# Two-layer trunk with grouped-query and windowed attention and gated merge

A Trainium2 kernel in Tile, and a series of changes to it. Each change is traced through the code, then its result is given.

The kernel runs two layers over 528 tokens, with features on the partitions, and forms each projection on TensorE from float32r high and low parts of weights and activations. Most weight chunks stream through the tags raw, whi and wlo; most other tiles share the tags of the pool slots, each with a fixed number of slots. `product` calls `tick()` after each span, and two `Side` queues use those ticks to place global attention and windowed attention between the projections. ScalarE and VectorE empty the PSUM banks, apply softmax, gates and the inverse root mean square in `rbc`, and GPSIMD does powers and some subtractions. Dependency tracking orders the accesses of each tile, slot releases order the tiles of one tag, and `tc.issue_after` adds order on one engine.

## The inputs

The reference program's inputs, by name, type and shape:

~~~text
x: float32 [1, 512, 1024]
meta_tokens: float32 [16, 1024]
norm_g: float32 [2, 1024]
w_in: float32 [2, 1024, 5376]
q_norm_g: float32 [2, 64]
k_norm_g: float32 [2, 64]
na_rpb: float32 [2, 8, 15, 31]
w_o_attn: float32 [2, 512, 1024]
w_o_na: float32 [2, 512, 1024]
w_out: float32 [2, 1024, 1024]
final_norm_g: float32 [1024]
~~~

## The kernel

This version passes the check below. Parts that the changes do not touch are left out, as marked.

~~~python
from collections import deque
from contextlib import ExitStack
import numpy as np
import concourse.bass as bass
import concourse.tile as tile
from concourse import mybir
from concourse.masks import make_identity
from concourse._compat import with_exitstack
F32 = mybir.dt.float32
F32R = mybir.dt.float32r
I32 = mybir.dt.int32
AF = mybir.ActivationFunctionType
ALU = mybir.AluOpType
AX = mybir.AxisListType
P = 128
D = 1024
KT = 8
GW, GH = 64, 8
NREAL = GW * GH
NMETA = 16
NTOK = NREAL + NMETA
HALF = NTOK // 2
NKEY = NTOK + 2 * NMETA
LAST = NTOK - P
HD = 64
EPS = 1e-6
NEG = -1e30
DEPTH = 2
GQA_AT = ({"scores": (0, 2), "transposes": (3, 4), "meta": 5, "sums": (5, 7)},
          {"scores": (0, 1), "transposes": (3, 6), "meta": 6, "sums": (5, 7)})
NA_AT = ({"stages": (0, 2, 5, 5, 5, 7), "values": (3, 4, 6)},
         {"stages": (0, 2, 4, 5, 5, 7), "values": (3, 4, 5)})
NORM_AT = ({"tokens": (1, 4, 6), "squares": (2, 2, 2, 3, 2), "heads": (2, 3, 5, 7, 6), "values": (1, 4)},
           {"tokens": (1, 3, 5), "squares": (2, 2, 2, 3, 2), "heads": (2, 3, 5, 7, 6), "values": (1, 4)})
GQA_AT_TICK, NA_AT_TICK = (0, 0), (1, 1)
QA, KA, VA, ZA, QB, KB, VB, ZB, GA, GB = 0, 4, 5, 6, 10, 14, 18, 22, 26, 34
WOA, WOB, WOUT = 42, 46, 50
NCHUNK = 58
LAG = 3
BLK = ((0, 0, 208), (208, 64, 272), (480, 208, 272), (752, 352, 208))
BLK_META = (176, 112, 112, 176)
def _window_index():
    key = list(range(192)) + [-1] * 16 + list(range(192, 320)) + [-1] * 16 + list(range(320, 512)) + [-1] * 16
    idx = np.empty((P, 960), np.int64)
    for b, (base, k0, n) in enumerate(BLK):
# ... lines 46 to 58 left out
def _rope_tables():
    p = np.arange(NREAL)
    row = np.concatenate([(p % GH), np.zeros(NMETA)]).astype(np.float32)
    col = np.concatenate([(p // GH), np.zeros(NMETA)]).astype(np.float32)
    inv = (np.float32(10000.0) ** (-np.arange(0, 32, 2, dtype=np.float32) / np.float32(32))).astype(np.float32)
    ar, ac = row[:, None] * inv[None], col[:, None] * inv[None]
    ang = np.concatenate([ar, ar, ac, ac], axis=-1).astype(np.float32)
    cos, sin = np.cos(ang).T, np.sin(ang).T
    sign = np.where(np.arange(HD) % 32 < 16, -1.0, 1.0).astype(np.float32)[:, None]
    return (np.ascontiguousarray(np.concatenate([cos, cos])).astype(np.float32),
            np.ascontiguousarray(np.concatenate([sin * sign, sin * sign])).astype(np.float32))
@with_exitstack
def trunk_kernel(ctx: ExitStack, tc: tile.TileContext, xT, w, gn, gf, bias, rope, out):
    nc = tc.nc
    PS = bass.MemoryType.PSUM
    cpool = ctx.enter_context(tc.tile_pool(name="cpool", bufs=1))
    slots = ctx.enter_context(tc.tile_pool(name="slots", bufs=1))
    tiny = ctx.enter_context(tc.tile_pool(name="tiny", bufs=2))
    dpool = ctx.enter_context(tc.tile_pool(name="dpool", bufs=1, space=bass.MemoryType.DRAM))
    ps_p = ctx.enter_context(tc.tile_pool(name="ps_p", bufs=2, space=PS))
    ps_s = ctx.enter_context(tc.tile_pool(name="ps_s", bufs=1, space=PS))
    ps_t = ctx.enter_context(tc.tile_pool(name="ps_t", bufs=2, space=PS))
    ps_a = ctx.enter_context(tc.tile_pool(name="ps_a", bufs=1, space=PS))
    BUFS = {"h": 16, "M": 16, "O": 8, "K": 4, "T": 2, "R": 2, "B": 9, "E": 6, "G": 8, "KB": 4, "KR": 2, "raw": 3, "whi": 4, "wlo": 4}
    def slot(tag, name, dt=F32):
        return slots.tile([P, NKEY if tag in ("KB", "KR") else NTOK], dt, tag=tag, bufs=BUFS[tag], name=name)
    def bank(pool, name, tag):
        return pool.tile([P, 512], F32, tag=tag, name=name)
    def transposed(ps, src, n=P):
        nc.tensor.transpose(ps, src, ident[:n, :n])
    zero = cpool.tile([P, P], F32, name="zero")
    nc.vector.memset(zero, 0.0)
    warm = bank(ps_t, "warm", "tp")
    with tc.high_priority():
        for _ in range(10):
            nc.tensor.matmul(warm[:, :P], zero, zero, start=True, stop=True)
    gains = cpool.tile([P, DEPTH * KT + KT + 2 * DEPTH], F32, name="gains")
    nc.scalar.dma_start(gains, gn)
    one = cpool.tile([P, 1], F32, name="one")
    nc.vector.memset(one, 1.0)
    nc.scalar.activation(one, one, AF.Exp)
    minus_half = cpool.tile([P, 1], F32, name="minus_half")
    nc.vector.memset(minus_half, -0.5)
    ident = cpool.tile([P, P], F32, name="ident")
    make_identity(nc, ident)
    means = cpool.tile([P, 52], F32, name="means")
    nc.vector.memset(means, 0.0)
    nc.vector.memset(means[:, 50:52], 1.0 / D)
# ... lines 107 to 109 left out
    means_r = cpool.tile([P, 52], F32R, name="means_r")
# ... lines 111 to 116 left out
    for kind, (cols, n, dt) in {"ga": (256, 1, F32R), "na": (512, 1, F32R), "mm": (NMETA, 1, F32R), "pm": (32, 1, F32)}.items():
        padded[kind] = deque(cpool.tile([P, cols], dt, name=f"{kind}{i}") for i in range(n))
        for t in padded[kind]:
            nc.gpsimd.memset(t.bitcast(F32) if dt is F32R else t, 0.0)
    def pad_tile(kind):
        padded[kind].rotate(1)
        return padded[kind][0]
    x1d = dpool.tile([NREAL, D], F32, name="x1d")
    def rows(hh):
        return slice(HD * hh, HD * hh + HD), slice(HD - HD * hh, P - HD * hh)
    split_at = {}
    def split(hi, lo, src):
        with tc.high_priority():
            split_at["hi"] = nc.scalar.copy(hi, src)
            split_at["any"] = nc.vector.tensor_sub(lo, src, hi.bitcast(F32))
    def newton(out, x, tmp):
        nc.vector.scalar_tensor_tensor(tmp, out, -0.5, out, op0=ALU.mult, op1=ALU.mult)
        nc.vector.tensor_mul(tmp, tmp, x)
        return nc.vector.scalar_tensor_tensor(out, tmp, 1.5, out, op0=ALU.add, op1=ALU.mult)
    def rsqrt(out, x):
        with tc.high_priority():
            e = minus_half.unsqueeze(2) if len(x.shape) == 3 else minus_half
            return nc.gpsimd.tensor_tensor(out, x, e.to_broadcast(list(x.shape)), op=ALU.pow)
    order = []
    for l in range(DEPTH):
        cols = [QA, QA + 1, QA + 2, QA + 3, KA, VA]
        for j in range(4):
            cols += [KB + j, QB + j, VB + j, ZB + j, ZA + j]
        order += [(l, c, i) for c in cols for i in range(2)]
        if l == 0:
            order = order[1:2] + order[3:]
        for gate, wo in ((GB, WOB), (GA, WOA)):
            for m in range(8 + LAG):
                order += [(l, gate + m, 0), (l, gate + m, 1)] if m < 8 else []
# ... lines 151 to 154 left out
    def in_turn(dst, src):
        with ExitStack() as held:
            if "load" in split_at:
                held.enter_context(tc.issue_after(split_at["load"].ins))
            split_at["load"] = nc.sync.dma_start(dst, src)
    def weights(l, c, half, ahead=3):
        for l_, c_, i in order[len(ready):place[l, c, half] + ahead]:
            name = f"{l_}_{c_}_{i}"
            raw = slots.tile([P, 4 * P], F32, tag="raw", bufs=BUFS["raw"], name="raw" + name)
            nc.sync.dma_start(raw, w[l_, c_][:, 4 * P * i:4 * P * (i + 1)])
            hi, lo = (slots.tile([P, 4 * P], F32R, tag=tag, bufs=BUFS[tag], name=tag + name) for tag in ("whi", "wlo"))
            cast = nc.scalar.copy(hi, raw)
            sub = nc.gpsimd.tensor_sub(lo, raw, hi.bitcast(F32))
            split_at["weights"] = cast.ins, sub.ins
            ready.append((hi, lo))
        return ready[place[l, c, half]]
    LOAD = ["KR", "KR", "bias", "bias", "KB", "T", "T", "raw"]
    KEEP = ["K"] * 4 + ["KB"] * 3 + ["R"] + ["O"] * 8
    last_raw, last_w = {}, {}
    def last_load(us):
        for u in us:
            tag = LOAD[u % KT]
            t = slots.tile([P, 960 if tag == "bias" else 4 * P], F32, tag=tag, bufs=2 if tag == "bias" else BUFS[tag],
                           name=f"rawl{u}") if tag in ("raw", "bias") else slot(tag, f"rawl{u}")
            last_raw[u] = t[:, :4 * P]
            in_turn(last_raw[u], w[DEPTH - 1, WOUT + u % KT][:, 4 * P * (u // KT):4 * P * (u // KT + 1)])
    def last_split(us):
        for u in us:
            hi, lo = (slot(tag, f"wl{u}{tag}", F32R)[:, :4 * P] for tag in ("h", KEEP[u]))
            cast = nc.scalar.copy(hi, last_raw[u])
            sub = nc.gpsimd.tensor_sub(lo, last_raw[u], hi.bitcast(F32))
            split_at["weights"] = cast.ins, sub.ins
            last_w[u] = hi, lo
    l = 0
    class Side:
        def __init__(self, phases):
            self.phases, self.now, self.todo, self.due, self.every = phases, 0, deque(), {}, None
        def tick(self):
            self.now += 1
            if self.every:
                self.every()
            for part in self.due.pop(self.now, ()):
                part()
            if self.todo and self.now % 4 == self.phases[l] and self.todo[0][0]():
                for after, part in self.todo.popleft()[1]():
                    if after == 0:
                        part()
                    else:
                        self.due.setdefault(self.now + after, []).append(part)
        def later(self, after, part):
            self.due.setdefault(self.now + after, []).append(part)
        def finish(self):
            while self.todo or self.due:
                self.tick()
    side_na, side_gqa = Side(NA_AT_TICK), Side(GQA_AT_TICK)
    def tick():
        side_na.tick()
        side_gqa.tick()
    def product(l, c, rhs, full, halves=(0, 1), name="pp", spans=None):
        ws = [weights(l, c, i) for i in halves]
        n = 4 * len(ws)
        for a, b in spans or (((0, HALF), (HALF, NTOK)) if full else ((0, NREAL),)):
            ps = bank(ps_p, f"{name}{l}_{c}_{a}", "pp")[:, :b - a]
            for i in range(n):
                wh, wl = (t[:, P * (i % 4):P * (i % 4 + 1)] for t in ws[i // 4])
                rh, rl = rhs[i]
                nc.tensor.matmul(ps, wh, rh[:, a:b], start=i == 0, stop=False)
                nc.tensor.matmul(ps, wh, rl[:, a:b], start=False, stop=False)
                nc.tensor.matmul(ps, wl, rh[:, a:b], start=False, stop=i == n - 1)
                if not full and i == 3 and n == 8:
                    tick()
            with tc.high_priority():
                yield ps, a, b
            tick()
    h_last = {}
    def normed(l, k, x, n):
        hi, lo = slot("h", f"hh{l}_{k}", F32R), slot("h", f"hl{l}_{k}", F32R)
        h_last["hi"] = nc.scalar.mul(hi[:, :n], x, g_in[l][:, k:k + 1])
        h_last["lo"] = nc.vector.scalar_tensor_tensor(lo[:, :n], x, g_in[l][:, k:k + 1], hi[:, :n].bitcast(F32),
                                                      op0=ALU.mult, op1=ALU.subtract)
        return hi, lo
    def squared(first, x, n, name):
        sq = slot("R" if first else "G", f"sq{name}")
        h_last["square"] = nc.scalar.activation(sq[:, :n], x, AF.Square)
        return sq
    def add_squares(ss, x, n, name, eng):
        sq = squared(ss is None, x, n, name)
        if ss is None:
            return sq
        eng.tensor_add(ss[:, :n], ss[:, :n], sq[:, :n])
        return ss
    def token_tiles(n):
        return [P * t for t in range(4)] + ([LAST] if n > NREAL else [])
    def split_squares(ss, n, name, tag="G"):
        sh, sl = slot(tag, f"ssh{name}", F32R), slot(tag, f"ssl{name}", F32R)
        split(sh[:, :n], sl[:, :n], ss[:, :n])
        return sh, sl
    def inverse_rms(ss, n, name):
        tt = token_tiles(n)
        k = len(tt)
        sh, sl = ss
        ps = bank(ps_t, f"ms{name}", "tp")
        for t, a in enumerate(tt):
            for i, v in enumerate((sh, sl)):
                nc.tensor.matmul(ps[:, 2 * t:2 * t + 2], v[:, a:a + P], mean_d, start=i == 0, stop=i == 1)
        mx = tiny.tile([P, 5], F32, tag="mx", name=f"mx{name}")
        rx = tiny.tile([P, 5], F32, tag="rx", name=f"rx{name}")
        with tc.high_priority():
            nc.vector.tensor_scalar_add(mx[:, :k], ps[:, :2 * k].rearrange("p (t i) -> p t i", i=2)[:, :, 0], EPS)
        return mx, rx, rsqrt(rx[:, :k], mx[:, :k])
    pieces, xs, h, done = {}, [], [], [None, None]
    def in_order(part):
        with ExitStack() as held:
            for ins in done:
                if ins is not None:
                    held.enter_context(tc.issue_after(ins))
            part()
    def piece(c, i):
        raw = slot("K", f"rawp{c}_{i}")[:, :2 * P]
        hi, lo = (slot("O", f"w{'hl'[v]}p{c}_{i}", F32R)[:, :2 * P] for v in range(2))
        nc.sync.dma_start(raw, w[0, c][:, 2 * P * i:2 * P * (i + 1)])
        done[0] = nc.scalar.copy(hi, raw).ins
        done[1] = nc.gpsimd.tensor_sub(lo, raw, hi.bitcast(F32)).ins
        pieces[c, i] = hi, lo
    def half(c):
        weights(0, c, 1, 1)
        done[:] = split_at["weights"]
    def feature(k):
        xs.append(slot("M", f"x0_{k}"))
        nc.sync.dma_start(xs[k], xT[k])
        h.append(normed(0, k, xs[k], NTOK))
        done[0] = h_last["hi"].ins
# ... lines 287 to 289 left out
    def input_squares(ks):
        return [squared(k == 0, xs[k], NTOK, f"0_{k}") for k in ks]
    def sum_up(sqs):
        for sq in sqs:
            nc.vector.tensor_add(total["ss"], total["ss"], sq)
# ... lines 295 to 304 left out
    for c, ps in ((QA, [bank(ps_p, f"pp0_{QA}_{a}", "pp")[:, :HALF] for a, _ in ends]),
                  (QA + 1, ps_s.tile([P, 2, 512], F32, tag="S", name=f"pp0_{QA + 1}"))):
# ... lines 307 to 314 left out
    for l in range(DEPTH):
        last = l == DEPTH - 1
        full = not last
        N = NTOK if full else NREAL
        def project(c, full=full, l=l):
            return first[c] if l == 0 and c in first else product(l, c, h, full)
        cos, sin = slot("B", f"cos{l}"), slot("B", f"sin{l}")
        nc.sync.dma_start(cos, rope[0])
        nc.sync.dma_start(sin, rope[1])
        mps = ps_s.tile([P, 2, 512], F32, tag="S", name=f"mh{l}")
        def sum_squares(j, n, qh, ql):
            for i, (a, b) in enumerate(((0, HALF), (HALF, n))):
                for v in (qh, ql):
                    nc.tensor.matmul(mps[:10, i, :b - a], sel_h[j], v[:, a:b], start=j == 0 and v is qh,
                                     stop=j == 4 and v is ql, skip_group_check=True)
        def rotated(c, g, full, name):
            n, j = NTOK if full else NREAL, c - QA
            q, sq = slot("E", f"{name}{l}_{c}"), slot("G", f"{name}s{l}_{c}")
            qh, ql = slot("G", f"{name}h{l}_{c}", F32R), slot("G", f"{name}l{l}_{c}", F32R)
            for ps, a, b in project(c, full):
                nc.scalar.mul(q[:, a:b], ps, g)
                nc.scalar.activation(qh[:, a:b], ps, AF.Square)
                evac["last"] = nc.scalar.activation(sq[:, a:b], ps, AF.Square)
            with tc.high_priority():
                evac["low"] = nc.vector.tensor_sub(ql[:, :n], sq[:, :n], qh[:, :n].bitcast(F32))
            side_gqa.later(NORM_AT[l]["squares"][j], lambda: sum_squares(j, n, qh, ql))
            def rotate():
                sh = slot("G", f"{name}r{l}_{c}")
                nc.vector.stream_shuffle(sh[:, :n], q[:, :n], [(i + 16) % 32 for i in range(32)])
                nc.vector.tensor_mul(sh[:, :n], sh[:, :n], sin[:, :n])
                nc.vector.tensor_mul(q[:, :n], q[:, :n], cos[:, :n])
                nc.vector.tensor_add(q[:, :n], q[:, :n], sh[:, :n])
            return q, rotate
        evac = {}
        up, down = slice(0, HD), slice(HD, P)
        def halves_of(tag, name, x, n, eng):
            hi = slot(tag, name, F32R)
            nc.scalar.copy(hi[:, :n], x[:, :n])
            lo = x.bitcast(F32R)
            eng.tensor_sub(lo[:, :n], x[:, :n], hi[:, :n].bitcast(F32))
            return hi, lo
        def move(dst, d, src, s, n):
            nc.sync.dma_start(dst[d, :n].bitcast(F32), src[s, :n].bitcast(F32))
        def stack_q(tag, name, q, n, eng):
            hi, lo = halves_of(tag, name + "b", q, n, eng)
            first = slot(tag, name + "a", F32R)
            move(first, up, hi, up, n)
            move(first, down, lo, up, n)
            move(hi, up, lo, down, n)
            return first, hi
        def stack_k(tag, name, k, n, eng):
            both = []
            for i, t in enumerate(halves_of(tag, name + "h0", k, n, eng)):
                pair = [slot(tag, f"{name}{'hl'[i]}{hh}", F32R) if hh or i else t for hh in range(2)]
                for hh in (1, 0):
                    for to in (up, down):
                        if pair[hh] is not t or to is down:
                            move(pair[hh], to, t, (up, down)[hh], n)
                both.append(pair)
            return list(zip(*both))
        def stack_soon(tag, name, k, n):
            pairs = []
            for hh, r in enumerate((up, down)):
                kh, kl = slot(tag, f"{name}h{hh}", F32R), slot(tag, f"{name}l{hh}", F32R)
                for to in (up, down):
                    if hh and to is up:
                        continue
                    nc.scalar.copy(kh[to, :n], k[r, :n])
                    nc.vector.tensor_sub(kl[to, :n], k[r, :n], kh[to, :n].bitcast(F32))
                    if hh:
                        move(kh, up, kh, down, n)
                        move(kl, up, kl, down, n)
                pairs.append((kh, kl))
            return pairs
        def score(ps, q, k, qs, ks):
            nc.tensor.matmul(ps, q[:, qs], k[0][:, ks], start=True, stop=False)
            nc.tensor.matmul(ps, q[:, qs], k[1][:, ks], start=False, stop=True)
        rbc = slot("R", f"rbc{l}")
        st = {}
        def norm_split():
            st["ss"] = split_squares(total["ss"], NTOK, f"{l}")
        def norm_root():
            st["mx"], st["rx"], st["root"] = inverse_rms(st["ss"], NTOK, f"{l}")
        def meta_columns():
            with tc.issue_after(st["root"].ins):
                for j in range(4):
                    nc.gpsimd.tensor_copy(qmeta[:, j], qs[j][:, NREAL:])
        def norm_spread():
            ps = bank(ps_t, f"rb{l}", "tp")
            for t in range(4):
                nc.tensor.transpose(ps[:, P * t:P * (t + 1)], st["rx"][:, t:t + 1].to_broadcast([P, P]), ident)
            nc.scalar.copy(rbc[:, :NREAL], ps)
            ps = bank(ps_t, f"rbm{l}", "tp")
            nc.tensor.transpose(ps[:, :P], st["rx"][:, 4:5].to_broadcast([P, P]), ident)
            nc.scalar.copy(rbc[:, NREAL:], ps[:, P - NMETA:P])
        Q2, qmeta = [None] * 8, tiny.tile([P, 4, NMETA], F32, tag="qmt", bufs=1, name=f"qmt{l}")
        def stack_pair(j):
            with tc.issue_after(evac["last"].ins):
                Q2[2 * j:2 * j + 2] = stack_q("M", f"Q2{l}_{j}", qs[j], NREAL, nc.vector)
        qs, turn = [], None
        for j in range(4):
            q, rotate = rotated(QA + j, g_q[l], full, "q")
            qs.append(q)
            with tc.issue_after(evac["low"].ins):
                if l == 0 and j < 2:
                    sum_up(late[j])
                if l == 0 and j == 0:
                    turn = rotate
                    with tc.issue_after(evac["last"].ins):
                        late.append(input_squares((7,)))
                else:
                    if turn:
                        turn()
                    turn = None
                    rotate()
            if j > 1:
                stack_pair(j - 2)
            if j == 0:
                for after, part in zip(NORM_AT[l]["tokens"], (norm_split, norm_root, norm_spread)):
                    side_gqa.later(after, part)
                if full:
                    side_gqa.later(5, meta_columns)
        k, rotate = rotated(KA, g_k[l], True, "k")
        rotate()
        stack_pair(2)
        def pair_factors(t, c, n, name):
            f = slot("G", f"pf{name}{l}") if n > 1 else tiny.tile([P, P], F32, tag="pf", bufs=1, name=f"pf{name}{l}")
            f = f[:, :P * n].rearrange("p (n h d) -> p n h d", n=n, h=2)
            nc.vector.tensor_copy(f, st["r3"][:, t, c].rearrange("p t (n h) -> p (t n) h", h=2).unsqueeze(3)
                                  .to_broadcast([P, n, 2, HD]))
            return f.rearrange("p n h d -> p n (h d)")
        def head_means():
            st["msb"] = slot("G", f"msb{l}")
            nc.scalar.copy(st["msb"][:10].rearrange("p (i t) -> p i t", i=2), mps[:10, :, :HALF])
        def head_roots():
            ps = bank(ps_a, f"mt{l}", "avn")
            for t, a in enumerate(token_tiles(NTOK)):
                nc.tensor.transpose(ps[:, 10 * t:10 * t + 10], st["msb"][:10, a:a + P], ident[:10, :10])
            mh = tiny.tile([P, 50], F32, tag="mh", bufs=1, name=f"mh{l}")
            rh = tiny.tile([P, 50], F32, tag="rh", bufs=1, name=f"rh{l}")
# ... lines 455 to 460 left out
            tm = tiny.tile([P, 5, 8], F32, tag="tmh", bufs=1, name=f"tmh{l}")
# ... lines 462 to 467 left out
            st["r8"] = tiny.tile([P, 4, 8], F32, tag="r8", name=f"r8_{l}")
            nc.vector.tensor_scalar_mul(st["r8"], r[:, 0:4], 0.125)
        def keys_scaled():
            ps = bank(ps_t, f"rk{l}", "tp")
            for t in range(4):
                nc.tensor.transpose(ps[:, P * t:P * (t + 1)], st["fk"][:, t], ident)
            nc.vector.tensor_mul(k[:, :NREAL], k[:, :NREAL], ps)
            ps = bank(ps_t, f"rkm{l}", "tp")
            nc.tensor.transpose(ps[:, :P], st["fm"][:, 0], ident)
            nc.vector.tensor_mul(k[:, NREAL:], k[:, NREAL:], ps[:, P - NMETA:P])
            KA2.extend(stack_soon("K", f"KA{l}", k, NTOK))
        def meta_queries():
            ps = bank(ps_t, f"rqm{l}", "tp")
            qm = tiny.tile([P, 4, NMETA], F32, tag="qm", bufs=1, name=f"qm{l}")
            f = pair_factors(slice(4, 5), slice(0, 8), 4, "q")
            for j in range(4):
                nc.tensor.transpose(ps[:, P * j:P * (j + 1)], f[:, j], ident)
            nc.vector.tensor_mul(qm, qmeta, ps.rearrange("p (j t) -> p j t", j=4)[:, :, P - NMETA:])
            t = tiny.tile([P, 2, 2, 32], F32R, tag="Q2m", bufs=1, name=f"Q2m{l}")
            for hh in range(2):
                r, o = rows(hh)
                src = qm[r].rearrange("p (v j) t -> p v (j t)", v=2)
                nc.vector.tensor_copy(t[r, :, hh], src)
                nc.vector.tensor_sub(t[o, :, hh], src, t[r, :, hh].bitcast(F32))
            Q2m.extend(t[:, v].rearrange("p h t -> p (h t)") for v in range(2))
        KA2, Q2m, started = [], [], []
        for after, part in zip(NORM_AT[l]["heads"], (head_means, head_roots, keys_scaled, meta_queries,
                                                  lambda: started.append(1))):
            if full or part is not meta_queries:
                side_gqa.later(after, part)
        def scaled(tag, c, name, full):
            t = slot(tag, name)
            for ps, a, b in project(c, full):
                evac["v"] = nc.vector.tensor_mul(t[:, a:b], ps, rbc[:, a:b])
            return t
        def values(v, out, tiles, name):
            n = tiles[0][2]
            ps = bank(ps_t, f"vt{name}", "tp")
# ... lines 506 to 515 left out
        v = scaled("E", VA, f"va{l}", True)
        with tc.issue_after(evac["v"].ins):
            stack_pair(3)
        VA2 = tiny.tile([P, 5, 2, 2, HD], F32R, tag="VA2", bufs=1, name=f"VA2{l}")
        side_gqa.later(NORM_AT[l]["values"][0], lambda v=v, VA2=VA2: values(v, VA2, [(t, P * t, P) for t in range(4)], f"a{l}"))
        side_gqa.later(NORM_AT[l]["values"][1], lambda v=v, VA2=VA2: values(v, VA2, [(4, NTOK - 32, 32)], f"am{l}"))
        def silu_gate(tag, c, name):
            t, th = slot(tag, name), slot(tag, name + "t")
            for ps, a, b in project(c):
                nc.vector.scalar_tensor_tensor(t[:, a:b], ps, 0.5, rbc[:, a:b], op0=ALU.mult, op1=ALU.mult)
                nc.scalar.activation(th[:, a:b], t[:, a:b], AF.Tanh)
            nc.vector.scalar_tensor_tensor(t[:, :N], th[:, :N], 1.0, t[:, :N], op0=ALU.add, op1=ALU.mult)
            return t
        def combine(tag, o, hh, av, c0, n):
            r, q = rows(hh)
            t = slot(tag, f"cmb{nc.next_id()}")
            nc.scalar.copy(t[r, :n], av[q, :n])
            nc.vector.tensor_add(o[r, c0:c0 + n], av[r, :n], t[r, :n])
        def gated(tag, o, gate, name):
            hi, lo = slot(tag, name + "h", F32R), slot(tag, name + "l", F32R)
            nc.vector.tensor_mul(o[:, :N], o[:, :N], gate[:, :N])
            split(hi[:, :N], lo[:, :N], o[:, :N])
            return hi, lo
        def rows2(v):
            return v.rearrange("p s d -> p (s d)")
        def split_down(t, tp, rows, a, b):
            with tc.high_priority():
                nc.scalar.copy(t[:rows, a:b], tp)
                nc.vector.tensor_sub(t[rows:2 * rows, a:b], tp, t[:rows, a:b].bitcast(F32))
        zgate, oa, o_t = {}, [None] * 4, {}
        def softmax(q, qs, kv, n, scale, name):
            S = ps_s.tile([P, 2, 512], F32, tag="S", name=f"S{name}")
            for i in range(2):
                score(S[:n, i, :HALF], q, KA2[kv], qs, slice(HALF * i, HALF * (i + 1)))
            st = tiny.tile([P, 4], F32, tag="st", bufs=6, name=f"st{name}")
            p = slot("M", f"P{name}")
            with tc.high_priority():
                nc.vector.tensor_reduce(st[:n, 0:1], S[:n, :, :HALF], axis=AX.XY, op=ALU.max, negate=True)
                nc.vector.tensor_scalar_mul(st[:n, 1:2], st[:n, 0:1], scale)
                nc.scalar.activation(p[:n].rearrange("p (i k) -> p i k", i=2), S[:n, :, :HALF], AF.Exp,
                                     bias=st[:n, 1:2], scale=scale, accum_out=st[:n, 2:3])
            nc.vector.reciprocal(st[:n, 3:4], st[:n, 2:3])
            nc.vector.tensor_scalar_mul(p[:n], p[:n], st[:n, 3:4])
            return p
        def global_unit(kv, parts, n, name, done):
            width = n * len(parts)
            per = min(4, 512 // width)
            c = {"p": [], "t": []}
            def scores(i):
                q, qs, scale = parts[i]
                c["p"].append(softmax(q, qs, kv, n, scale, f"{name}_{i}"))
            def transposes(kt):
                tp = bank(ps_t, f"pt{name}_{kt}", "tp")
                for i in range(per):
                    for t, p in enumerate(c["p"]):
                        o = width * i + n * t
                        transposed(tp[:, o:o + n], p[:n, P * (kt + i):P * (kt + i + 1)], n)
                th, tl = slot("G", f"pth{name}_{kt}", F32R), slot("G", f"ptl{name}_{kt}", F32R)
                split(th[:, :width * per], tl[:, :width * per], tp[:, :width * per])
                for i in range(per):
                    for v in (th, tl):
                        c["t"].append((VA2[:, kt + i, kv], v[:, width * i:width * (i + 1)]))
            def meta_transposes():
                tp = bank(ps_t, f"ptm{name}", "tp")
                for t, p in enumerate(c["p"]):
                    transposed(tp[:32, n * t:n * t + n], p[:n, NTOK - 32:NTOK], n)
                tm = pad_tile("ga")
                split_down(tm, tp[:32, :width], 32, 0, width)
                c["t"].append((VA2[:, 4, kv], tm[:, :width]))
            def sums(first, last):
                if first == 0:
                    c["av"] = bank(ps_a, f"av{name}", "avg")[:, :width]
                for i in range(first, last):
                    nc.tensor.matmul(c["av"], rows2(c["t"][i][0]), c["t"][i][1], start=i == 0, stop=i == 8)
                if last == 9:
                    done(c["av"])
            steps = [(at, lambda i=i: scores(i)) for i, at in zip(range(len(parts)), GQA_AT[l]["scores"])]
            n_t = 4 // per
            for i, (at, then) in enumerate(zip(GQA_AT[l]["transposes"][:n_t], GQA_AT[l]["sums"][-n_t:])):
                steps.append((at, lambda kt=per * i: transposes(kt)))
                f = 2 * per * (i + 1)
                steps.append((then, lambda a=2 * per * i, b=f + (f == 8): sums(a, b)))
            steps.append((GQA_AT[l]["meta"], meta_transposes))
            return sorted(steps, key=lambda x: x[0])
        def meta_done(kv, av):
            t = slot("G", f"cmb{nc.next_id()}")
            for hh in range(2):
                r, q = rows(hh)
                nc.scalar.copy(t[r, :2 * NMETA], av[q, 2 * NMETA * hh:2 * NMETA * (hh + 1)])
            for hh in range(2):
                r, q = rows(hh)
                for jj in range(2):
                    c = 2 * NMETA * hh + NMETA * jj
                    nc.vector.tensor_add(o_t[2 * kv + jj][r, NREAL:], av[r, c:c + NMETA], t[r, NMETA * jj:NMETA * (jj + 1)])
        def unit_done(hd, i, av):
            j, hh = hd // 2, hd % 2
            if j not in o_t:
                o_t[j] = slot("T", f"oa{l}_{j}")
            combine("G", o_t[j], hh, av, 256 * i, 256)
            if hh == 1 and i == 1:
                oa[j] = gated("O", o_t[j], zgate[j], f"oa{l}_{j}")
        def start_meta(kv):
            for j in (2 * kv, 2 * kv + 1):
                if j not in o_t:
                    o_t[j] = slot("T", f"oa{l}_{j}")
            return global_unit(kv, [(Q2m[kv], slice(0, 64), 0.125)], 64, f"m{l}_{kv}", lambda av: meta_done(kv, av))
        def start_unit(hd, i):
            parts = [(Q2[hd], slice(P * t, P * (t + 1)), st["r8"][:, t, hd:hd + 1]) for t in (2 * i, 2 * i + 1)]
            return global_unit(hd // 4, parts, P, f"{l}_{hd}_{i}", lambda av: unit_done(hd, i, av))
        for hd in range(8):
            if full and hd % 4 == 1:
                side_gqa.todo.append((lambda started=started: started, lambda kv=hd // 4: start_meta(kv)))
            for i in range(2):
                ok = (lambda started=started: started) if (hd % 2, i) != (1, 1) else (lambda j=hd // 2: j in zgate)
                side_gqa.todo.append((ok, lambda hd=hd, i=i: start_unit(hd, i)))
        ob, kvq, zb = [None] * 4, {}, {}
        def windowed_head(hd):
            j, hh, nm = hd // 2, hd % 2, f"{l}_{hd}"
            c = {}
            def prepare():
                c["bias"] = slots.tile([P, 960], F32, tag="bias", bufs=2, name=f"bias{nm}")
                nc.sync.dma_start(c["bias"], bias[l, hd])
                c["k"], c["q"] = kvq[j]["k2"][hh], kvq[j]["q2"][hh]
            def scores():
                S = ps_s.tile([P, 2, 512], F32, tag="S", name=f"Sb{nm}")
                st = tiny.tile([P, 3, 4], F32, tag="stb", bufs=3, name=f"stb{nm}")
# ... lines 642 to 658 left out
                if full:
                    ps = bank(ps_t, f"sm{nm}", "tp")[:NMETA, :NMETA]
                    score(ps, c["q"], c["k"], slice(NREAL, NTOK), slice(NKEY - NMETA, NKEY))
                    sm = tiny.tile([NMETA, 4], F32, tag="sm", name=f"smt{nm}")
# ... lines 663 to 684 left out
            def transposes2():
                pb = c["p"]
                tp = bank(ps_t, f"tb{nm}", "tp")
                transposed(tp[:, 0:P], pb[2][:, 144:272])
                transposed(tp[:, P:2 * P], pb[3][:, 0:P])
                transposed(tp[:64, 2 * P:3 * P], pb[0][:, 0:64])
                transposed(tp[:64, 3 * P:4 * P], pb[3][:, P:P + 64])
                c["b"] = bh, bl = slot("B", f"tbh{nm}", F32R), slot("B", f"tbl{nm}", F32R)
                split(bh[:, :256], bl[:, :256], tp[:, :256])
                split_down(bh, tp[:64, 256:512], 64, 256, 512)
            def transposes3():
                pb = c["p"]
                tp = bank(ps_t, f"tc{nm}", "tp")
                for b in range(4):
                    transposed(tp[:32, P * b:P * (b + 1)], pb[b][:, BLK_META[b]:BLK_META[b] + 32])
                c["m"] = pad_tile("na")
                split_down(c["m"], tp[:32], 32, 0, 512)
            def sums():
                VB2, o = kvq[j]["v2"], kvq[j]["o"]
                av = bank(ps_a, f"avb{nm}", "avn")
                seq = [(0, c["m"], 0, 0, 512)]
                for t in c["a"]:
                    seq += [(1, t, 0, 0, 256), (2, t, 256, 128, 384)]
                bh, bl = c["b"]
                seq += [(4, bh, 256, 0, 128), (5, bh, 384, 384, 512), (3, bh, 0, 256, 512), (3, bl, 0, 256, 512)]
                for i, (u, t, c0, a, b) in enumerate(seq):
                    nc.tensor.matmul(av[:, a:b], rows2(VB2[:, u, hh]), t[:, c0:c0 + b - a], start=i == 0,
                                     stop=i == len(seq) - 1, skip_group_check=True)
                combine("B", o, hh, av, 0, NREAL)
                if full:
                    av = bank(ps_t, f"avbm{nm}", "tp")
                    nc.tensor.matmul(av[:, :NMETA], rows2(VB2[:, 0, hh]), c["mt"], start=True, stop=True)
                    combine("B", o, hh, av[:, :NMETA], NREAL, NMETA)
                if hh == 1:
                    ob[j] = gated("M", o, zb[j], f"ob{l}_{j}")
            return prepare, scores, transposes1, transposes2, transposes3, sums
        stacks = {"next": 0, "scored": 0}
        def stack_next():
            c = kvq.get(stacks["next"], {})
            j = stacks["next"]
            if "k_done" in c and "k2" not in c and stacks["scored"] >= 2 * j:
                c["k2"] = stack_k("KB", f"KB{l}_{j}", c["k"], NKEY, nc.gpsimd)
            elif "q_done" in c and "k2" in c:
                c["q2"] = stack_q("B", f"QB{l}_{j}", c["q"], N, nc.gpsimd)
                stacks["next"] += 1
        side_na.every = stack_next
        def window_values(j, i):
            vb = kvq[j]["v"]
            if i == 0:
                kvq[j]["v2"] = tiny.tile([P, 6, 2, 2, HD], F32R, tag="VB2", bufs=1, name=f"VB2{l}_{j}")
                kvq[j]["o"] = slot("B", f"ob{l}_{j}")
            tiles = ([(1, 64, P), (2, 192, P), (3, 320, P)], [(4, 0, 64), (5, 448, 64)], [(0, NTOK - 32, 32)])[i]
            values(vb, kvq[j]["v2"], tiles, f"{'bcd'[i]}{l}_{j}")
        def start_head(hd):
            steps = list(zip(NA_AT[l]["stages"], windowed_head(hd)))
            if hd % 2 == 0:
                steps += [(at, lambda i=i: window_values(hd // 2, i)) for i, at in enumerate(NA_AT[l]["values"])]
            return sorted(steps, key=lambda x: x[0])
        for hd in range(8):
            side_na.todo.append((lambda j=hd // 2: "v" in kvq.get(j, {}) and "q2" in kvq[j], lambda hd=hd: start_head(hd)))
        for j in range(4):
# ... lines 746 to 758 left out
            for ps, a, b in project(QB + j):
                nc.vector.scalar_tensor_tensor(qb[:, a:b], ps, 0.125, rbc[:, a:b], op0=ALU.mult, op1=ALU.mult)
            kvq[j]["q_done"] = True
            kvq[j]["v"] = scaled("E", VB + j, f"vb{l}_{j}", True)
            zb[j] = silu_gate("E", ZB + j, f"zb{l}_{j}")
            zgate[j] = silu_gate("E", ZA + j, f"za{l}_{j}")
        def merge_gate(c, m):
            t = slot("E", f"mg{l}_{c}_{m}")
            for ps, a, b in project(c + m):
                nc.vector.tensor_mul(t[:, a:b], ps, rbc[:, a:b])
                nc.scalar.activation(t[:, a:b], t[:, a:b], AF.Tanh, scale=0.5)
            return t
        def merge_half(m, t, c, br, out, spans=None):
            for ps, a, b in product(l, c + m // 2, br, full, (m % 2,), f"y{m % 2}", spans):
                nc.vector.scalar_tensor_tensor(out[:, a:b], t[:, a:b], 1.0, ps, op0=ALU.add, op1=ALU.mult)
                yield a, b
        mb, gates = [], {}
        for m in range(8 + LAG):
            if m < 8:
                gates[m] = merge_gate(GB, m)
            if m == LAG - 1:
                side_na.finish()
            if m >= LAG:
                mb.append(slot("B", f"mb{l}_{m - LAG}"))
                for _ in merge_half(m - LAG, gates[m - LAG], WOB, ob, mb[m - LAG]):
                    pass
        mixed = []
        for m in range(8 + LAG):
            if m < 8:
                gates[m] = merge_gate(GA, m)
            if m == LAG - 1:
                side_gqa.finish()
            if m >= LAG:
                ma = slot("G", f"ma{l}_{m - LAG}")
                hi, lo = slot("M", f"mxh{l}_{m}", F32R), slot("M", f"mxl{l}_{m}", F32R)
                end = m == 7 + LAG
                for a, b in merge_half(m - LAG, gates[m - LAG], WOA, oa, ma):
                    if (end and full) or b == N:
                        a = a if end else 0
                        nc.vector.tensor_add(ma[:, a:b], ma[:, a:b], mb[m - LAG][:, a:b])
                        split(hi[:, a:b], lo[:, a:b], ma[:, a:b])
                mixed.append((hi, lo))
                if last and m > 7:
                    last_split(((0, 1, 2), (3, 4, 5), (6, 7))[m - 8])
            if last and m == 4:
                last_load(range(KT))
        if last:
            break
        h, total["ss"], xr = [], None, []
        for m in range(8):
            while len(xr) < min(8, m + 3):
                xr.append(slot("G", f"xr{l}_{len(xr)}"))
                nc.sync.dma_start(xr[-1], xT[len(xr) - 1])
            x = xr[m]
# ... lines 813 to 835 left out
    sums = tiny.tile([P, 50], F32, tag="mh", bufs=1, name="sums")
# ... lines 837 to 865 left out
def kernel(x, meta_tokens, norm_g, w_in, q_norm_g, k_norm_g, na_rpb, w_o_attn, w_o_na, w_out, final_norm_g):
# ... lines 867 to 893 left out
    for name, a in ins.items():
        a = np.ascontiguousarray(a)
        arrays[f"in_{name}_dram"] = a
        aps[name] = nc.dram_tensor(f"in_{name}_dram", a.shape, _mybir.dt.from_np(a.dtype), kind="ExternalInput").ap()
    out = nc.dram_tensor("out_0_dram", (NREAL, D), _mybir.dt.float32, kind="ExternalOutput").ap()
# ... lines 899 to 904 left out
~~~

## The check

Each version is built for the chip and then run in the instruction-level simulator with its race detector on. The run must end, and the outputs must be finite and agree with the reference within bounds. A version can fail by a data race (a PSUM bank conflict among them), a semaphore race, a deadlock, NaN or inf, wrong values, a read of memory that it has not written, or a refusal by the build. The simulator fills memory that was never written with NaN and refuses most reads of bytes that still belong to an earlier tile. Tile gives a tile its slot at its first write; tiles of one tag take their slots in the order in which the code first writes them, while other ready work may be reordered; a deadlock over slots is found when the kernel is built.

## Change 1, to the kernel above

This one passes the check and is taken as given; a later change starts from it.

~~~diff
--- before.py
+++ after.py
@@ -136,7 +136,7 @@
     def rsqrt(out, x):
         with tc.high_priority():
             e = minus_half.unsqueeze(2) if len(x.shape) == 3 else minus_half
-            return nc.gpsimd.tensor_tensor(out, x, e.to_broadcast(list(x.shape)), op=ALU.pow)
+            nc.gpsimd.tensor_tensor(out, x, e.to_broadcast(list(x.shape)), op=ALU.pow)
     order = []
     for l in range(DEPTH):
         cols = [QA, QA + 1, QA + 2, QA + 3, KA, VA]
@@ -259,9 +259,9 @@
                 nc.tensor.matmul(ps[:, 2 * t:2 * t + 2], v[:, a:a + P], mean_d, start=i == 0, stop=i == 1)
         mx = tiny.tile([P, 5], F32, tag="mx", name=f"mx{name}")
         rx = tiny.tile([P, 5], F32, tag="rx", name=f"rx{name}")
-        with tc.high_priority():
-            nc.vector.tensor_scalar_add(mx[:, :k], ps[:, :2 * k].rearrange("p (t i) -> p t i", i=2)[:, :, 0], EPS)
-        return mx, rx, rsqrt(rx[:, :k], mx[:, :k])
+        nc.vector.tensor_scalar_add(mx[:, :k], ps[:, :2 * k].rearrange("p (t i) -> p t i", i=2)[:, :, 0], EPS)
+        rsqrt(rx[:, :k], mx[:, :k])
+        return mx, rx
     pieces, xs, h, done = {}, [], [], [None, None]
     def in_order(part):
         with ExitStack() as held:
@@ -344,6 +344,8 @@
                 nc.vector.tensor_mul(sh[:, :n], sh[:, :n], sin[:, :n])
                 nc.vector.tensor_mul(q[:, :n], q[:, :n], cos[:, :n])
                 nc.vector.tensor_add(q[:, :n], q[:, :n], sh[:, :n])
+                if full and name == "q":
+                    nc.gpsimd.tensor_copy(qmeta[:, j], q[:, NREAL:])
             return q, rotate
         evac = {}
         up, down = slice(0, HD), slice(HD, P)
@@ -394,11 +396,7 @@
         def norm_split():
             st["ss"] = split_squares(total["ss"], NTOK, f"{l}")
         def norm_root():
-            st["mx"], st["rx"], st["root"] = inverse_rms(st["ss"], NTOK, f"{l}")
-        def meta_columns():
-            with tc.issue_after(st["root"].ins):
-                for j in range(4):
-                    nc.gpsimd.tensor_copy(qmeta[:, j], qs[j][:, NREAL:])
+            st["mx"], st["rx"] = inverse_rms(st["ss"], NTOK, f"{l}")
         def norm_spread():
             ps = bank(ps_t, f"rb{l}", "tp")
             for t in range(4):
@@ -432,8 +430,6 @@
             if j == 0:
                 for after, part in zip(NORM_AT[l]["tokens"], (norm_split, norm_root, norm_spread)):
                     side_gqa.later(after, part)
-                if full:
-                    side_gqa.later(5, meta_columns)
         k, rotate = rotated(KA, g_k[l], True, "k")
         rotate()
         stack_pair(2)
~~~

## Change 2, to the kernel above

~~~diff
--- before.py
+++ after.py
@@ -97,6 +97,8 @@
     one = cpool.tile([P, 1], F32, name="one")
     nc.vector.memset(one, 1.0)
     nc.scalar.activation(one, one, AF.Exp)
+    eighth = cpool.tile([P, 1], F32, name="eighth")
+    nc.vector.memset(eighth, 0.125)
     minus_half = cpool.tile([P, 1], F32, name="minus_half")
     nc.vector.memset(minus_half, -0.5)
     ident = cpool.tile([P, P], F32, name="ident")
@@ -524,7 +526,10 @@
             for ps, a, b in project(c):
                 nc.vector.scalar_tensor_tensor(t[:, a:b], ps, 0.5, rbc[:, a:b], op0=ALU.mult, op1=ALU.mult)
                 nc.scalar.activation(th[:, a:b], t[:, a:b], AF.Tanh)
-            nc.vector.scalar_tensor_tensor(t[:, :N], th[:, :N], 1.0, t[:, :N], op0=ALU.add, op1=ALU.mult)
+            with ExitStack() as held:
+                if "max" in newest:
+                    held.enter_context(tc.issue_after(newest["max"].ins))
+                nc.vector.scalar_tensor_tensor(t[:, :N], th[:, :N], 1.0, t[:, :N], op0=ALU.add, op1=ALU.mult)
             return t
         def combine(tag, o, hh, av, c0, n):
             r, q = rows(hh)
@@ -542,7 +547,7 @@
             with tc.high_priority():
                 nc.scalar.copy(t[:rows, a:b], tp)
                 nc.vector.tensor_sub(t[rows:2 * rows, a:b], tp, t[:rows, a:b].bitcast(F32))
-        zgate, oa, o_t = {}, [None] * 4, {}
+        zgate, oa, o_t, newest = {}, [None] * 4, {}, {}
         def softmax(q, qs, kv, n, scale, name):
             S = ps_s.tile([P, 2, 512], F32, tag="S", name=f"S{name}")
             for i in range(2):
@@ -550,7 +555,7 @@
             st = tiny.tile([P, 4], F32, tag="st", bufs=6, name=f"st{name}")
             p = slot("M", f"P{name}")
             with tc.high_priority():
-                nc.vector.tensor_reduce(st[:n, 0:1], S[:n, :, :HALF], axis=AX.XY, op=ALU.max, negate=True)
+                newest["max"] = nc.vector.tensor_reduce(st[:n, 0:1], S[:n, :, :HALF], axis=AX.XY, op=ALU.max, negate=True)
                 nc.vector.tensor_scalar_mul(st[:n, 1:2], st[:n, 0:1], scale)
                 nc.scalar.activation(p[:n].rearrange("p (i k) -> p i k", i=2), S[:n, :, :HALF], AF.Exp,
                                      bias=st[:n, 1:2], scale=scale, accum_out=st[:n, 2:3])
@@ -766,7 +771,7 @@
             t = slot("E", f"mg{l}_{c}_{m}")
             for ps, a, b in project(c + m):
                 nc.vector.tensor_mul(t[:, a:b], ps, rbc[:, a:b])
-                nc.scalar.activation(t[:, a:b], t[:, a:b], AF.Tanh, scale=0.5)
+                split_at["gate"] = nc.scalar.activation(t[:, a:b], t[:, a:b], AF.Tanh, scale=0.5)
             return t
         def merge_half(m, t, c, br, out, spans=None):
             for ps, a, b in product(l, c + m // 2, br, full, (m % 2,), f"y{m % 2}", spans):
@@ -786,6 +791,10 @@
         for m in range(8 + LAG):
             if m < 8:
                 gates[m] = merge_gate(GA, m)
+            if last and m == 7:
+                weights(l, WOA + 3, 1, 1)
+                with tc.issue_after(split_at["gate"].ins):
+                    last_split((0, 1, 2))
             if m == LAG - 1:
                 side_gqa.finish()
             if m >= LAG:
@@ -796,10 +805,14 @@
                     if (end and full) or b == N:
                         a = a if end else 0
                         nc.vector.tensor_add(ma[:, a:b], ma[:, a:b], mb[m - LAG][:, a:b])
-                        split(hi[:, a:b], lo[:, a:b], ma[:, a:b])
+                        with ExitStack() as held:
+                            if last and m in (7, 8):
+                                held.enter_context(tc.issue_after(split_at["weights"][0]))
+                            split(hi[:, a:b], lo[:, a:b], ma[:, a:b])
                 mixed.append((hi, lo))
-                if last and m > 7:
-                    last_split(((0, 1, 2), (3, 4, 5), (6, 7))[m - 8])
+                if last and m in (7, 8):
+                    with tc.issue_after(split_at["hi"].ins):
+                        last_split(((3, 4, 5), (6, 7))[m - 7])
             if last and m == 4:
                 last_load(range(KT))
         if last:
~~~

The change adds a constant eighth, holds silu_gate's last product behind the newest maximum, and starts last_split one iteration earlier, with issue_after ordering it against split. Two things are to be checked: whether the h and KEEP slots that last_split takes have had their last readers by then, and whether all the added issue_after edges and slot waits can be satisfied in one order.

`last_split` takes an h slot for each `hi` and `KEEP[u]` for each `lo`: K for units 0 to 3, KB for 4 to 6, R for 7. The h tiles and `rbc` are read last by `merge_gate(GA, 7)`, traced just before the first `last_split`. K's readers end with `side_gqa.finish()` at m = 2. The windowed keys ended earlier, so `rawl4` and units 4 to 6 fill KB's four slots exactly.

On ScalarE the new edges form one chain: the last tanh, casts 0 to 2, the copy at m = 7, casts 3 to 5, the copy at m = 8, casts 6 and 7. Each points to an earlier instruction. `weights(l, WOA + 3, 1, 1)` traces the last weight casts before the chain; with them, four chunks are still unread, for four whi slots.

`silu_gate`'s product also points back. The maximum needs S, whose preceding holder, a global or a windowed softmax, is traced earlier. A global one frees S once it has its P; eight Q2 tiles, at most six of `ob` and that unit's two P tiles fit 16 M slots, and older P tiles go with their own unit's transposes. No reader of the new gate is traced yet, so none of this waits for the held product.

Verdict: it passes the check.

Result: the version passed the check.

## Change 3, on top of change 2

~~~diff
--- before.py
+++ after.py
@@ -209,9 +209,12 @@
             while self.todo or self.due:
                 self.tick()
     side_na, side_gqa = Side(NA_AT_TICK), Side(GQA_AT_TICK)
+    ending = []
     def tick():
         side_na.tick()
         side_gqa.tick()
+        while ending:
+            ending.pop(0)()
     def product(l, c, rhs, full, halves=(0, 1), name="pp", spans=None):
         ws = [weights(l, c, i) for i in halves]
         n = 4 * len(ws)
@@ -374,9 +377,9 @@
                             move(pair[hh], to, t, (up, down)[hh], n)
                 both.append(pair)
             return list(zip(*both))
-        def stack_soon(tag, name, k, n):
+        def stack_soon(tag, name, k, n, hh):
             pairs = []
-            for hh, r in enumerate((up, down)):
+            for hh, r in ((hh, (up, down)[hh]),):
                 kh, kl = slot(tag, f"{name}h{hh}", F32R), slot(tag, f"{name}l{hh}", F32R)
                 for to in (up, down):
                     if hh and to is up:
@@ -442,7 +445,7 @@
         def pair_factors(t, c, n, name):
             f = slot("G", f"pf{name}{l}") if n > 1 else tiny.tile([P, P], F32, tag="pf", bufs=1, name=f"pf{name}{l}")
             f = f[:, :P * n].rearrange("p (n h d) -> p n h d", n=n, h=2)
-            nc.vector.tensor_copy(f, st["r3"][:, t, c].rearrange("p t (n h) -> p (t n) h", h=2).unsqueeze(3)
+            nc.scalar.copy(f, st["r3"][:, t, c].rearrange("p t (n h) -> p (t n) h", h=2).unsqueeze(3)
                                   .to_broadcast([P, n, 2, HD]))
             return f.rearrange("p n h d -> p n (h d)")
         def head_means():
@@ -477,7 +480,8 @@
             ps = bank(ps_t, f"rkm{l}", "tp")
             nc.tensor.transpose(ps[:, :P], st["fm"][:, 0], ident)
             nc.vector.tensor_mul(k[:, NREAL:], k[:, NREAL:], ps[:, P - NMETA:P])
-            KA2.extend(stack_soon("K", f"KA{l}", k, NTOK))
+            KA2.extend(stack_soon("K", f"KA{l}", k, NTOK, 0))
+            side_gqa.later(4, lambda: KA2.extend(stack_soon("K", f"KA{l}", k, NTOK, 1)))
         def meta_queries():
             ps = bank(ps_t, f"rqm{l}", "tp")
             qm = tiny.tile([P, 4, NMETA], F32, tag="qm", bufs=1, name=f"qm{l}")
@@ -555,10 +559,11 @@
             st = tiny.tile([P, 4], F32, tag="st", bufs=6, name=f"st{name}")
             p = slot("M", f"P{name}")
             with tc.high_priority():
-                newest["max"] = nc.vector.tensor_reduce(st[:n, 0:1], S[:n, :, :HALF], axis=AX.XY, op=ALU.max, negate=True)
-                nc.vector.tensor_scalar_mul(st[:n, 1:2], st[:n, 0:1], scale)
-                nc.scalar.activation(p[:n].rearrange("p (i k) -> p i k", i=2), S[:n, :, :HALF], AF.Exp,
-                                     bias=st[:n, 1:2], scale=scale, accum_out=st[:n, 2:3])
+                newest["max"] = nc.vector.tensor_tensor_reduce(
+                    p[:n].rearrange("p (i k) -> p i k", i=2), S[:n, :, :HALF], scale[:n].unsqueeze(2).to_broadcast([n, 2, HALF]),
+                    1.0, -3e38, ALU.mult, ALU.max, st[:n, 0:1])
+                nc.scalar.mul(st[:n, 1:2], st[:n, 0:1], -1.0)
+                nc.scalar.activation(p[:n], p[:n], AF.Exp, bias=st[:n, 1:2], scale=1.0, accum_out=st[:n, 2:3])
             nc.vector.reciprocal(st[:n, 3:4], st[:n, 2:3])
             nc.vector.tensor_scalar_mul(p[:n], p[:n], st[:n, 3:4])
             return p
@@ -623,7 +628,7 @@
             for j in (2 * kv, 2 * kv + 1):
                 if j not in o_t:
                     o_t[j] = slot("T", f"oa{l}_{j}")
-            return global_unit(kv, [(Q2m[kv], slice(0, 64), 0.125)], 64, f"m{l}_{kv}", lambda av: meta_done(kv, av))
+            return global_unit(kv, [(Q2m[kv], slice(0, 64), eighth)], 64, f"m{l}_{kv}", lambda av: meta_done(kv, av))
         def start_unit(hd, i):
             parts = [(Q2[hd], slice(P * t, P * (t + 1)), st["r8"][:, t, hd:hd + 1]) for t in (2 * i, 2 * i + 1)]
             return global_unit(hd // 4, parts, P, f"{l}_{hd}_{i}", lambda av: unit_done(hd, i, av))
@@ -715,13 +720,16 @@
                 for i, (u, t, c0, a, b) in enumerate(seq):
                     nc.tensor.matmul(av[:, a:b], rows2(VB2[:, u, hh]), t[:, c0:c0 + b - a], start=i == 0,
                                      stop=i == len(seq) - 1, skip_group_check=True)
-                combine("B", o, hh, av, 0, NREAL)
+                def collect(av=av):
+                    combine("B", o, hh, av, 0, NREAL)
+                    if full:
+                        combine("B", o, hh, c["avm"], NREAL, NMETA)
+                    if hh == 1:
+                        ob[j] = gated("M", o, zb[j], f"ob{l}_{j}")
                 if full:
-                    av = bank(ps_t, f"avbm{nm}", "tp")
-                    nc.tensor.matmul(av[:, :NMETA], rows2(VB2[:, 0, hh]), c["mt"], start=True, stop=True)
-                    combine("B", o, hh, av[:, :NMETA], NREAL, NMETA)
-                if hh == 1:
-                    ob[j] = gated("M", o, zb[j], f"ob{l}_{j}")
+                    c["avm"] = bank(ps_t, f"avbm{nm}", "tp")[:, :NMETA]
+                    nc.tensor.matmul(c["avm"], rows2(VB2[:, 0, hh]), c["mt"], start=True, stop=True)
+                ending.append(collect)
             return prepare, scores, transposes1, transposes2, transposes3, sums
         stacks = {"next": 0, "scored": 0}
         def stack_next():
@@ -783,6 +791,8 @@
                 gates[m] = merge_gate(GB, m)
             if m == LAG - 1:
                 side_na.finish()
+                while ending:
+                    ending.pop(0)()
             if m >= LAG:
                 mb.append(slot("B", f"mb{l}_{m - LAG}"))
                 for _ in merge_half(m - LAG, gates[m - LAG], WOB, ob, mb[m - LAG]):
~~~

The change fuses softmax's scaling and maximum, builds KA2 in two steps, moves pair_factors to the scalar engine, and defers the windowed heads' combines to ending. Two things are to be checked: whether the avn and tp banks read by collect can always be released for the next sums, and whether KA2[1] is appended from an intact k before any softmax uses it.

`sums` now writes its avn bank, and in the first layer a tp bank, then appends `collect`. The outer `tick` runs both sides and empties `ending`, so inside `product` the readers are traced in the same tick. Heads start at least four ticks apart, so that precedes the next `sums`. Parts of `side_gqa` in between rotate through the second tp bank. After `side_na.finish()` the list is drained explicitly; a `collect` waits for its own head's matmuls and no later `sums`, so the banks come free, and `ob` is complete before m = LAG.

`keys_scaled` scales k in place, stacks half 0 and queues half 1 four ticks later. `stack_soon` only reads k, whose E tile is held until that read; K has four slots for the four tiles. `started` comes one tick after `keys_scaled`. At least eight units with kv = 0, 32 ticks, precede kv = 1, so `KA2[1]` exists. The fused maximum has S as its one PSUM input, which the Trainium skill's page "PSUM — Partial Sum Buffer" permits on VectorE. It now first writes P in M, so `silu_gate`'s held product waits for that slot too; eight Q2 tiles, at most six of `ob` by then and the unit's two P tiles fit the 16.

Verdict: it passes the check.

Result: the version passed the check.

## Change 4, on top of change 1

~~~diff
--- before.py
+++ after.py
@@ -30,7 +30,7 @@
           {"scores": (0, 1), "transposes": (3, 6), "meta": 6, "sums": (5, 7)})
 NA_AT = ({"stages": (0, 2, 5, 5, 5, 7), "values": (3, 4, 6)},
          {"stages": (0, 2, 4, 5, 5, 7), "values": (3, 4, 5)})
-NORM_AT = ({"tokens": (1, 4, 6), "squares": (2, 2, 2, 3, 2), "heads": (2, 3, 5, 7, 6), "values": (1, 4)},
+NORM_AT = ({"tokens": (1, 4, 7), "squares": (2, 2, 2, 3, 2), "heads": (2, 3, 5, 7, 6), "values": (1, 4)},
            {"tokens": (1, 3, 5), "squares": (2, 2, 2, 3, 2), "heads": (2, 3, 5, 7, 6), "values": (1, 4)})
 GQA_AT_TICK, NA_AT_TICK = (0, 0), (1, 1)
 QA, KA, VA, ZA, QB, KB, VB, ZB, GA, GB = 0, 4, 5, 6, 10, 14, 18, 22, 26, 34
@@ -136,7 +136,7 @@
     def rsqrt(out, x):
         with tc.high_priority():
             e = minus_half.unsqueeze(2) if len(x.shape) == 3 else minus_half
-            nc.gpsimd.tensor_tensor(out, x, e.to_broadcast(list(x.shape)), op=ALU.pow)
+            return nc.gpsimd.tensor_tensor(out, x, e.to_broadcast(list(x.shape)), op=ALU.pow)
     order = []
     for l in range(DEPTH):
         cols = [QA, QA + 1, QA + 2, QA + 3, KA, VA]
~~~

The change runs the first layer's norm_spread one tick later, at 7 instead of 6, and makes rsqrt return its instruction again. Two things are to be checked: whether norm_spread has written rbc before scaled first reads it for VA, and whether st["rx"] still holds the root's values when norm_spread transposes it.

After the first query, at j = 0, the three token parts are queued 1, 4 and 7 ticks on. Ticks come from `product`. For QA + 1 `project` returns `first[c]`, formed ahead of the layers, so that query adds none. QA + 2, QA + 3 and KA each run two spans with one tick after each, which makes six.

VA follows. `product` yields its first span before calling `tick()`, and `scaled` at once traces `nc.vector.tensor_mul(t[:, a:b], ps, rbc[:, a:b])` for columns 0 to 263. Only then does the seventh tick run `norm_spread`, whose `nc.scalar.copy(rbc[:, :NREAL], ps)` is the first write of this layer's `rbc`. The read stands before the write in the code, so no dependency makes it wait, and it reads a tile that holds nothing.

`st["rx"]` is written at tick 4, before the transposes at tick 7, and its slot is held for them. The instruction that `rsqrt` returns is ignored by the bare call in `inverse_rms`. The break is the first read of `rbc`.

Verdict: it reads memory that it has not written, or goes out of bounds.

Result: the version read memory that it had not written, or went out of bounds.

~~~text
RuntimeError: Attempt to read data for sbuf tensor rbc0_345 (id: 74) accessed memory that's uninitialized
~~~

## Change 5, on top of change 2

~~~diff
--- before.py
+++ after.py
@@ -79,14 +79,20 @@
     ps_s = ctx.enter_context(tc.tile_pool(name="ps_s", bufs=1, space=PS))
     ps_t = ctx.enter_context(tc.tile_pool(name="ps_t", bufs=2, space=PS))
     ps_a = ctx.enter_context(tc.tile_pool(name="ps_a", bufs=1, space=PS))
-    BUFS = {"h": 16, "M": 16, "O": 8, "K": 4, "T": 2, "R": 2, "B": 9, "E": 6, "G": 8, "KB": 4, "KR": 2, "raw": 3, "whi": 4, "wlo": 4}
+    BUFS = {"h": 16, "M": 8, "O": 8, "K": 4, "T": 2, "R": 2, "B": 9, "E": 6, "G": 8, "KB": 2, "KR": 2, "raw": 3, "whi": 4, "wlo": 4}
     def slot(tag, name, dt=F32):
-        return slots.tile([P, NKEY if tag in ("KB", "KR") else NTOK], dt, tag=tag, bufs=BUFS[tag], name=name)
+        n = NKEY if tag in ("KB", "KR") else NTOK + NMETA if tag == "K" else NTOK
+        return slots.tile([P, n], dt, tag=tag, bufs=BUFS[tag], name=name)
+    def two(tag, name, dt=F32):
+        if tag == "M":
+            t = slots.tile([P, 2, NTOK], dt, tag=tag, bufs=BUFS[tag], name=name)
+            return t[:, 0], t[:, 1]
+        return slot(tag, name + "a", dt), slot(tag, name + "b", dt)
     def bank(pool, name, tag):
         return pool.tile([P, 512], F32, tag=tag, name=name)
     def transposed(ps, src, n=P):
         nc.tensor.transpose(ps, src, ident[:n, :n])
-    zero = cpool.tile([P, P], F32, name="zero")
+    zero = slot("T", "zero")[:, :P]
     nc.vector.memset(zero, 0.0)
     warm = bank(ps_t, "warm", "tp")
     with tc.high_priority():
~~~

The change halves the slots of M and KB, widens K tiles by NMETA columns, defines a helper two for double-width M tiles, and takes zero from tag T. Two things are to be checked: whether the M and KB tiles alive together, as in mixed and stack_k, fit the new counts, and whether zero's last read precedes the reuse of its T slot.

`BUFS` gives M eight slots and KB two, while `slot` still makes M tiles of NTOK columns; no printed line calls `two`. `stack_pair` stacks four query pairs with `stack_q("M", ...)`, two tiles each, so the Q2 tiles fill M. The first unit's `scores(0)` fills the only S slot. Its `AF.Exp` must read S and first write `p`, a ninth M tile. The first Q2 tile to finish is `Q2[0]`, which `scores(1)` and head 0's second unit still read. `scores(1)` needs S first. S waits for the exponential, that for M, M for `Q2[0]`, and `Q2[0]` for S: the circle is closed.

KB is short as well: `stack_k` writes four tiles, and the two h tiles hold both slots while an l tile waits. Their readers, the windowed scores, write tag S after the first global unit, so the M circle already blocks them. `mixed`, needing 16 M slots, comes later still.

`zero` is read by ten warm-up matmuls, long before `o_t` uses T; that place holds.

Verdict: it deadlocks.

Result: the version deadlocked.

~~~text
DeadlockException: Deadlock detected!
Tile bias0_2_1762 (needed by I-1763, InstDMACopy from kernel.py::648) is waiting for a slot of tag 'bias' of pool 'slots' (bufs=2); all of that tag's slots are held by bias0_0_1228, bias0_1_1477.
Tile VA21_6856 (needed by I-7042, InstMemset from kernel.py::521) is waiting for a slot of tag 'VA2' of pool 'tiny' (bufs=1); all of that tag's slots are held by VA20_767.
Tile KB0_0l1_919 (needed by I-920, InstDMACopy from kernel.py::365) is waiting for a slot of tag 'KB' of pool 'slots' (bufs=2); all of that tag's slots are held by KB0_0h0_911, KB0_0h1_914.
[cut]
~~~
